# A change to a kernel

A Trainium2 kernel in raw Bass. Each change is traced through the code before it is run; then its result is given, and at the end why.

## The inputs

From the reference program:

~~~python
D_MODEL = 1024
BATCH = 1
SEQ = 256
DEPTH = 1
DEC_BATCH = 8
DEC_SEQ = 16
PAST_LEN = 512
CHUNK = 64
Q_BLOCK = 128
TOK_BLOCK = 128
EPS = 1e-6
H_A = 8
KVH_A = 2
GRP_A = H_A // KVH_A
DH_A = 64
H_IDX = 8
D_IDX = 64
TOPK_MAX = 256
H_B = 4
DK_B = 64
DV_B = 128
ROT_BASE = 10000.0
W_A = H_A * DH_A
W_B = H_B * DV_B
D_MIX = W_A + W_B
SPLIT_SIZES = (H_A * DH_A, KVH_A * DH_A, KVH_A * DH_A, H_IDX * D_IDX, D_IDX, H_IDX,
               H_B * DK_B, H_B * DK_B, H_B * DV_B, W_B)
D_IN = H_A * DH_A + 2 * KVH_A * DH_A + H_IDX * D_IDX + D_IDX + H_IDX + 2 * H_B * DK_B + H_B * DV_B + W_B
N_KEYS = 128
N_EXPERTS = N_KEYS * N_KEYS
PEER_HEADS = 8
PEER_TOPK = 16
D_PKEY = 256
D_PHALF = D_PKEY // 2
kernel_name = 'hybrid_dsa_retention_peer_stream_step'
_drawn_inputs = setup_inputs
def setup_inputs(seed: int = 0) -> dict:
    key = jax.random.key(seed)
    ks = jax.random.split(key, 16)
    def nrm(k, shape, s):
        return jax.random.normal(k, shape, jnp.float32) * s
    return {
        'x_prompt': nrm(ks[0], (BATCH, SEQ, D_MODEL), 1.0),
        'x_sample': nrm(ks[1], (DEC_BATCH, DEC_SEQ, D_MODEL), 1.0),
        'cache_attn_k': nrm(ks[2], (DEPTH, DEC_BATCH, PAST_LEN, KVH_A, DH_A), 1.0),
        'cache_attn_v': nrm(ks[3], (DEPTH, DEC_BATCH, PAST_LEN, KVH_A, DH_A), 1.0),
        'cache_idx_k': nrm(ks[4], (DEPTH, DEC_BATCH, PAST_LEN, D_IDX), 1.0),
        'state_retention': nrm(ks[5], (DEPTH, DEC_BATCH, H_B, DK_B, DV_B), 0.5),
        'ln1_g': 1.0 + nrm(ks[6], (DEPTH, D_MODEL), 0.02),
        'w_in': nrm(ks[7], (DEPTH, D_MODEL, D_IN), D_MODEL ** -0.5),
        'w_out': nrm(ks[8], (DEPTH, D_MIX, D_MODEL), D_MIX ** -0.5),
        'ln2_g': 1.0 + nrm(ks[9], (DEPTH, D_MODEL), 0.02),
        'peer_w_query': nrm(ks[10], (DEPTH, D_MODEL, PEER_HEADS * D_PKEY), D_MODEL ** -0.5),
        'peer_keys1': nrm(ks[11], (DEPTH, N_KEYS, D_PHALF), D_PHALF ** -0.5),
        'peer_keys2': nrm(ks[12], (DEPTH, N_KEYS, D_PHALF), D_PHALF ** -0.5),
        'peer_u': nrm(ks[13], (DEPTH, N_EXPERTS, D_MODEL), D_MODEL ** -0.5),
        'peer_v': nrm(ks[14], (DEPTH, N_EXPERTS, D_MODEL), PEER_HEADS ** -0.5),
        'ln_final_g': 1.0 + nrm(ks[15], (D_MODEL,), 0.02),
    }
def setup_inputs(seed=0):
    import zlib
    import numpy as np
    out = dict(_drawn_inputs(seed))
    spreads = {}
    factors = {}
    for name, (base, spread) in spreads.items():
        noise = np.random.default_rng([zlib.crc32(name.encode()), seed]).standard_normal(out[name].shape)
        drawn = base * np.exp(spread * noise) if base else spread * noise
        out[name] = jnp.asarray(drawn.astype(out[name].dtype))
    for name, factor in factors.items():
        out[name] = (out[name] * factor).astype(out[name].dtype)
    return out
~~~

## The kernel

This version passes the check below. Parts that the changes do not touch are left out, as marked.

~~~python
from contextlib import ExitStack
import numpy as np
import concourse.bass as bass
from concourse import mybir
F32 = mybir.dt.float32
BF16 = mybir.dt.bfloat16
U32 = mybir.dt.uint32
ALU = mybir.AluOpType
ACT = mybir.ActivationFunctionType
AX = mybir.AxisListType
P = 128
D = 1024
KC = D // P
TILES = 3
# ... lines 15 to 23 left out
HP, KP, NK = 8, 16, 128
UNITS = TILES * HP
# ... lines 26 to 64 left out
def build(nc, a, o):
    with ExitStack() as ctx:
        def sb(name, shape, dt=F32):
            return ctx.enter_context(nc.sbuf_tensor(name, shape, dt))
        def sem(name):
            return ctx.enter_context(nc.semaphore(name))
        x = sb("x", [P, TILES, D])
        ident = sb("ident", [P, P])
        ident_bf = sb("ident_bf", [P, P], BF16)
        pair = sb("pair", [P, P])
        side = sb("side", [P, 2])
        keysT = sb("keysT", [P, 2, NK])
        ids = sb("ids", [P, RING * KP], U32)
        gates = sb("gates", [P, RING * KP])
        kd = sb("kd", [P, 2 * HB + STREAMS * HB])
        m16 = sb("m16", [P, STEPS])
        iota = sb("iota", [P, KP])
        half4 = sb("half4", [P, HB])
        zdot = sb("zdot", [P, G])
        zact = sb("zact", [P, G])
        wgt = sb("wgt", [P, G])
        sumsq, ms, rstd = sb("sumsq", [P, 9]), sb("ms", [P, 9]), sb("rstd", [P, 9])
        bn6, mv = sb("bn6", [P, HB, 6]), sb("mv", [P, HB, 2])
        veps, rstd4 = sb("veps", [P, HB]), sb("rstd4", [P, HB])
        rowmax, negmax = sb("rowmax", [P, 8]), sb("negmax", [P, 8])
        esum, resum = sb("esum", [P, 8]), sb("resum", [P, 8])
        top8 = sb("top8", [P, 8])
        below, gsum, rgsum, euler = sb("below", [P, KP]), sb("gsum", [P, 1]), sb("rgsum", [P, 1]), sb("euler", [P, 1])
        rows = sb("rows", [P, 8, 2 * D])
        wt = sb("wt", [P, 6, KC * 512])
        masks = sb("masks", [P, 2 * D])
        work = sb("work", [P, 4128])
        keep = sb("keep", [P, 2048])
        last_ids = sb("last_ids", [P, 5], U32)
        root, half_sum = sb("root", [P, 1]), sb("half_sum", [P, 1])
        ps = ctx.enter_context(nc.psum_tensor("ps", [P, 8, 512], F32))
        psf = ps[:, :, :].rearrange("p b n -> p (b n)")
        rowf = rows[:, :, :].rearrange("p g n -> p (g n)")
        wtf = wt[:, :, :].rearrange("p s n -> p (s n)")
# ... lines 104 to 110 stand in the diff
        B = wtf[:, SLOT:3 * SLOT]
        C = wtf[:, 3 * SLOT:4 * SLOT]
        hT12 = at(B, 0, KC * 2 * P).rearrange("p (c t) -> p c t", c=KC)
        kT0 = at(B, 2048, 256).rearrange("p (s t) -> p s t", s=2)
        e8 = at(B, 2304, P)
        bar = at(B, 2432, 2 * P)
        hT0 = at(B, 2688, KC * P).rearrange("p (c t) -> p c t", c=KC)
        hnat = at(work, 0, 2 * D).rearrange("p (b n) -> p b n", b=2)
        g1b = at(work, 2048, D)
        w_kv = at(B, 3712, KC * NKV).rearrange("p (c n) -> p c n", c=KC)
        qiT0 = at(B, 3712, HI * P).rearrange("p (g h t) -> p g h t", h=HI, t=STEPS)
        WZ = 8 * 144
        relu0 = at(B, 6848, HI * P)
        score0 = at(B, 6144, P)
        bias0 = at(B, 6272, 64).bitcast(BF16)
        qaT0 = at(B, 6336, GRP * P).rearrange("p (g t) -> p g t", g=GRP)
        prob0 = at(B, 3712, 8 * P).rearrange("p (j t) -> p j t", j=8)
        probT0 = at(B, 6848, 8 * P)
        mixT0 = at(B, 4736, KC * P).rearrange("p (c t) -> p c t", c=KC)
        rot0 = at(work, 0, 512).rearrange("p (h e d) -> p h e d", h=2 * HB, e=2)
        prod0 = at(work, 512, 512)
        qT0 = at(work, 1536, 256).rearrange("p (s t) -> p s t", s=2)
        am0 = at(work, 1792, 512).rearrange("p (h i) -> p h i", h=HB)
        gs0 = at(work, 2304, 512)
        mixnat0 = at(work, 2816, 512)
        kvnat = (at(x[:, 1, :], 0, NKV), at(x[:, 1, :], NKV, NKV), at(x[:, 2, :], 0, NKV))
        kaT01 = at(x[:, 1, :], 2 * NKV, 2 * P)
        kaT2 = at(x[:, 2, :], NKV, P)
        kiw = at(x[:, 2, :], NKV + P, 2 * P)
        kiT2 = x[64:128, 2, NKV + P + 256:NKV + P + 384]
        wT2 = x[64:64 + HI, 2, NKV + P + 384:NKV + P + 512]
        g2b = at(keep, 0, D)
        vb0 = at(keep, 1024, 512)
        kdn0 = at(keep, 1536, 256).rearrange("p (h d) -> p h d", h=HB)
        cs_b = at(keep, 1792, 256).rearrange("p (t i q d) -> p t i q d", t=2, i=2, q=2)
        bias1 = at(keep, 1792, 128).bitcast(BF16)
        qiT1 = at(B, 7168, HI * P).rearrange("p (g h t) -> p g h t", h=HI, t=STEPS)
# ... lines 148 to 153 left out
        vb = {0: vb0, 1: at(B, 7552, 512), 2: at(C, 0, 512)}
# ... lines 155 to 183 left out
        qzb = at(B, 3712, D).rearrange("p (b k g t) -> p b k g t", b=STREAMS, k=KVH, g=GRP)
        selb = at(B, 2688, 512).bitcast(BF16).rearrange("p (b k t) -> p b k t", b=STREAMS, k=8)
        prob2 = at(B, 4736, 2 * 640).rearrange("p (b n) -> p b n", b=2)
        probT2 = at(B, 6016, 640)
        ckv = [at(C, off, 1024) for off in (2048, 3072, 0, 1024)]
        h2 = at(work, 0, D)
        h2r = [masks[:, :].rearrange("p (j n) -> p j n", j=2), at(B, 0, 2 * D).rearrange("p (j n) -> p j n", j=2),
               at(B, 2 * D, 2 * D).rearrange("p (j n) -> p j n", j=2)]
        h2T = at(work, 1024, D).rearrange("p (c t) -> p c t", c=KC)
        qT = at(work, 2048, 512).rearrange("p (b e t) -> p b e t", b=2, e=2)
        rest = (at(work, 2560, P), at(work, 3808, P))
        cand = at(work, 2688, 256)
        cand2 = at(work, 2944, 256)
        hot = at(work, 2688, 512).rearrange("p (e k r) -> p e k r", e=2, k=KP)
        diag = at(work, 3200, G * 64).rearrange("p (s n) -> p s n", s=G)
        spread = at(work, 3712, 2 * 2 * KP).rearrange("p (j e k) -> p j e k", j=2, e=2)
        flat = at(work, 3776, 2 * KP).rearrange("p (e k) -> p e k", e=2)
        top = at(work, 3936, 32).rearrange("p (e k) -> p e k", e=2)
        topi = at(work, 3968, 32).bitcast(U32).rearrange("p (e k) -> p e k", e=2)
        topf = at(work, 4000, 32).rearrange("p (e k) -> p e k", e=2)
        best = at(work, 4032, KP)
        besti = at(work, 4048, KP).bitcast(U32)
        rank = at(work, 4064, 32).bitcast(U32).rearrange("p (e k) -> p e k", e=2)
        rankf = at(work, 4096, 32).rearrange("p (e k) -> p e k", e=2)
        half_id = at(work, 3840, 32).rearrange("p (e k) -> p e k", e=2)
        ebest = at(work, 3808, 2 * KP).rearrange("p (b k) -> p b k", b=2)
        gfb = g2b
        ones = at(B, 4736, P)[0:1, :]
        def slot(region):
            return region.rearrange("p (c n) -> p c n", c=KC)
        held = {0: masks[:, :].rearrange("p (c n) -> p c n", n=256), 1: at(keep, D, D).rearrange("p (c n) -> p c n", n=256),
                2: at(B, 6656, 768).rearrange("p (c n) -> p c n", n=256), 3: at(B, 7872, 256).rearrange("p (c n) -> p c n", n=256)}
        def held_q(h, c):
            if h == 0:
                return held[0][:, c, :]
            return held[1][:, c, :] if c < 4 else held[2][:, c - 4, :] if c < 7 else held[3][:, 0, :]
# ... lines 220 to 232 stand in the diff
        cs_again, dm_again, s0_in, ret_in, gf_in = (sem(n) for n in ("cs_again", "dm_again", "s0_in", "ret_in", "gf_in"))
        cki_in = [sem(f"cki_in{i}") for i in range(4)]
        ckv_in = [sem(f"ckv_in{i}") for i in range(4)]
        dup_ps, h2r_set, h2r_in = sem("dup_ps"), sem("h2r_set"), sem("h2r_in")
        blank, warmed, half_set = sem("blank"), sem("warmed"), sem("half_set")
        kv_out, sp_out, ss_out, y_done = sem("kv_out"), sem("sp_out"), sem("ss_out"), sem("y_done")
        sqd, msd, rsd, hready, x1_done = (sem(n) for n in ("squares", "mean_square", "rstd", "h_ready", "x1_done"))
        gained = sem("x_gained")
        qmask_ps, qmask_set, dmask_set, same_set = (sem(n) for n in ("qmask_ps", "qmask_set", "dmask_set", "same_set"))
        half_ms, rooted, rsd_dve = sem("half_ms"), sem("rooted"), sem("rsd_dve")
        q_held = sem("q_held")
        v_landed = [sem(f"v_landed{i}") for i in range(3)]
        last_set = sem("last_set")
        y_half, half_sqd = sem("y_half"), sem("half_sqd")
        ones_set, gf_ps, gf_set = sem("ones_set"), sem("gf_ps"), sem("gf_set")
        ht_ps, ht_act, ht_dve = sem("ht_ps"), sem("ht_act"), sem("ht_dve")
        kv_ps, kv_sb, qi_ps, qi_sb, qa_ps, qa_sb = (sem(n) for n in ("kv_ps", "kv_sb", "qi_ps", "qi_sb", "qa_ps", "qa_sb"))
        vb_ps, vb_sb, qk_ps, rotated, gb_ps, gb_sb = (sem(n) for n in ("vb_ps", "vb_sb", "qk_ps", "rotated", "gb_ps", "gb_sb"))
        kt_ps, kt_sb, w_ps, wz_zero, wz_set = (sem(n) for n in ("kt_ps", "kt_sb", "w_ps", "wz_zero", "wz_set"))
        dots, relued, summed, scored, biased = (sem(n) for n in ("dots", "relued", "summed", "scored", "biased"))
        sc_ps, smax, expd, pscaled, pt_ps, pt_sb, pv_ps, pv_sb = (sem(n) for n in (
            "sc_ps", "smax", "expd", "pscaled", "pt_ps", "pt_sb", "pv_ps", "pv_sb"))
        rt_ps, rt_sb, s_ps, s_masked, kdec = (sem(n) for n in ("rt_ps", "rt_sb", "s_ps", "s_masked", "kdec"))
        o_ps, o_norm, o_var, o_rstd, sp_ps, sp_sb, ss_ps, ss_sb = (sem(n) for n in (
            "o_ps", "o_norm", "o_var", "o_rstd", "sp_ps", "sp_sb", "ss_ps", "ss_sb"))
        q_twice, qz_zero, qz_set, qz_used, kz_set = (sem(n) for n in ("q_twice", "qz_zero", "qz_set", "qz_used", "kz_set"))
        qzb_zero, qzb_set, sel_set = sem("qzb_zero"), sem("qzb_set"), sem("sel_set")
        mt_ps, mt_sb, wout = sem("mt_ps"), sem("mt_sb"), sem("wout")
        h2t_ps, h2t_act, h2t_dve = sem("h2t_ps"), sem("h2t_act"), sem("h2t_dve")
        q_ps, q_sb, sc2_ps, topped, best_set, gexp, chosen, spread_ps, picked = (sem(n) for n in (
            "q_ps", "q_sb", "sc2_ps", "topped", "best_set", "gexp", "chosen", "spread_ps", "picked"))
        dotted, gelued, weighed, diagd, acc, y_init, y_read, y_out = (sem(n) for n in (
            "dotted", "gelued", "weighed", "diagd", "acc", "y_init", "y_read", "y_out"))
        landed = [sem(f"landed{s}") for s in range(G)]
        chain = sem("dve_chain")
        DOTS, CACHE, OWN = (0, 2), 6, 14
        ATT = (0, 1, 3)
        PT = (0, 1, 5)
# ... lines 271 to 284 stand in the diff
            return {2: 10, 3: 24, 4: 34, 16: 232, 17: 248}.get(u, 16 * u - 34)
        def top16_at(u):
            return scores_at(u) + 3
        def gate_after(u):
            return top16_at(u) + (9 if u in FAST else 13) if u > 1 else 11
        def spread_at(u):
            return {1: 6, 2: 22, 15: 228, 16: 244}.get(u, 16 * u - 10)
        q_psum, sc_psum = ps[:, 4, 0:256], ps[:, 5, 0:256]
        def spread_psum(u):
            return ps[:, 5 if u else 4, 256:320]
        def own(u):
            return slice(u % RING * KP, (u % RING + 1) * KP)
        class Clock:
            now = -1
            def until(self, n):
                while self.now < n:
                    yield
            def tick(self, n, *gens):
                self.now = n
                for gen in gens:
                    next(gen, None)
        block = ctx.enter_context(nc.Block())
        @block.sync
        def _(sp):
            sp.dma_start(x[:, 0, :], a["x"][0]).then_inc(x_in[0], 16)
            sp.dma_start(g1b, a["ln1_g"].partition_broadcast(P)).then_inc(g1_in, 16)
            sp.dma_start(ident[:], a["ident"]).then_inc(ident_in, 16)
            sp.dma_start(w_kv.rearrange("p c n -> p (c n)"), a["w_kv"]).then_inc(w_in["kv"], 16)
            sp.dma_start(x[:, 1, :], a["x"][1]).then_inc(x_in[1], 16)
            sp.dma_start(at(rowf, 0, SLOT), a["w_qi"]).then_inc(w_in["qi"], 16)
            sp.dma_start(x[:, 2, :], a["x"][2]).then_inc(x_in[2], 16)
            for name, dst in (("e8", e8), ("bar", bar), ("pair", pair[:]), ("side", side[:]), ("m16", m16[:]),
                              ("iota", iota[:]), ("kd", kd[:]), ("cs", at(masks, 1536, 384)), ("dmask", at(masks, 0, 1024))):
                sp.dma_start(dst, a[name]).then_inc(small_in, 16)
            sp.dma_start(wt[:, 0, :], a["w_qa"]).then_inc(w_in["qa"], 16)
            for i, name in ((4, "qkb"), (3, "vb"), (5, "gb")):
                sp.dma_start(wt[:, i, :], a["w_" + name]).then_inc(w_in[name], 16)
            sp.dma_start(keysT[:, :, :].rearrange("p a b -> p (a b)"), a["keysT"]).then_inc(keys_in, 16)
            sp.dma_start(g2b, a["ln2_g"].partition_broadcast(P)).then_inc(keys_in, 16)
            for e in range(2):
                sp.dma_start(at(rowf, (2 + e) * SLOT, SLOT), a[f"w_out{e}"]).then_inc(w_in[f"out{e}"], 16)
# ... lines 326 to 337 stand in the diff
                for k, (c0, c1) in enumerate(((0, P), (P, 2 * P), (2 * P, 2 * P + DH))):
                    sp.dma_start(o["kv"][t][k], kvnat[t][:, c0:c1]).then_inc(kv_out, 16)
            sp.wait_ge(hready, TILES + 1)
            for q in range(2):
                for j in range(2):
                    sp.dma_start(h2r[0][64 * q:64 * q + 64, j, :], h2[64 * j:64 * j + 64, :]).then_inc(h2r_in, 16)
            load_q(1)
            sp.wait_ge(sc_ps, 3)
            sp.dma_start(at(keep, 1792, 256), a["cs"][:, 128:384]).then_inc(cs_again, 16)
            sp.wait_ge(y_init, 1)
            sp.dma_start(x[:, 0, :], a["dmask"]).then_inc(dm_again, 16)
            load_q(2)
# ... lines 350 to 363 stand in the diff
            sp.dma_start(s0, a["s0"].rearrange("e d q h v -> (e d) q h v")).then_inc(s0_in, 16)
            sp.dma_start(qtab, a["qtab"]).then_inc(ret_in, 16)
            load_q(4)
            sp.wait_ge(ss_sb, HB)
            sp.dma_start(o["state_s"].rearrange("e d q h v -> (e d) q h v"), s0).then_inc(ss_out, 16)
            def load_ckv(b):
                for k in range(2):
                    sp.dma_start(ckv[b % 4][:, k * PAST:(k + 1) * PAST], a["ckv"][b][k]).then_inc(ckv_in[b % 4], 16)
            load_ckv(0)
            load_ckv(1)
            sp.wait_ge(mt_ps, TILES)
            load_ckv(2)
            load_ckv(3)
            for b in range(4, STREAMS):
                sp.wait_ge(pv_ps, ATT[2] + b - 3)
                load_ckv(b)
                if b == 4:
                    load_q(5)
            sp.wait_ge(pv_ps, ATT[2] + STREAMS)
            sp.dma_start(x[:, 2, :], a["x"][2]).then_inc(x_again[2], 16)
            load_q(6)
            sp.wait_ge(hready, 2 * TILES)
            sp.dma_start(gfb[0:1, :], a["ln_final_g"].partition_broadcast(1)).then_inc(gf_in, 16)
            sp.wait_ge(y_out, 1)
            sp.dma_start(o["y"][0], x[:, 0, :]).then_inc(y_done, 16)
            sp.wait_ge(y_out, 2)
            sp.dma_start(o["y"][1], x[:, 1, :]).then_inc(y_done, 16)
            sp.wait_ge(y_out, 3)
            sp.dma_start(o["y"][2][:, 512:D], x[:, 2, 512:D]).then_inc(y_done, 16)
            sp.wait_ge(sp_out, 16)
            sp.wait_ge(ss_out, 16)
            sp.wait_ge(y_done, 16 * 4)
        @block.gpsimd
        def _(pool):
            def take_rstd(n):
                pool.wait_ge(msd, n + 1)
                pool.tensor_tensor(rstd[:, n:n + 1], ms[:, n:n + 1], half4[:, 0:1], ALU.pow).then_inc(rsd, 1)
            def group_rstd(t):
                pool.wait_ge(o_var, t + 1)
                pool.tensor_tensor(rstd4[:], veps[:], half4[:], ALU.pow).then_inc(o_rstd, 1)
            pool.memset(euler[:], float(np.e))
            pool.memset(half4[:], -0.5).then_inc(half_set, 1)
            pool.wait_ge(half_set, 1)
            for n in range(TILES):
                take_rstd(n)
            pool.wait_ge(kv_ps, TILES)
            pool.memset(wz, 0.0).then_inc(wz_zero, 1)
            group_rstd(0)
            pool.wait_ge(wout, 2)
            pool.memset(wz, 0.0).then_inc(wz_zero, 1)
            take_rstd(H2_STAT[0])
            def gate_exp(u):
                pool.wait_ge(best_set, u + 1)
                pool.tensor_tensor(ebest[:, u % 2, :], euler[:, 0:1].broadcast_to([P, KP]), below[:], ALU.pow).then_inc(gexp, 1)
            gate_exp(0)
            gates_after = {gate_after(u): u for u in range(1, UNITS)}
            def gather(n):
# ... lines 421 to 428 stand in the diff
                    ap=ids[:, own(n // KP).start + n % KP:own(n // KP).start + n % KP + 1], axis=0)).then_inc(landed[s], 16)
            def gather_last():
                first = UNITS * KP - 4
                pool.wait_ge(last_set, 1)
                half = [bass.IndirectOffsetOnAxis(ap=last_ids[:, j:j + 1], axis=0) for j in range(4)]
                quarter = bass.IndirectOffsetOnAxis(ap=last_ids[:, 4:5], axis=0)
                halves = a["uv"].rearrange("n (i d) -> (n i) d", i=2)
                quarters = a["uv"].rearrange("n (i d) -> (n i) d", i=4)
                for j in range(4):
                    pool.wait_ge(acc, (first + j - G) // 2 + 1)
                    s = (first + j) % G
                    pool.indirect_dma_start(row[s][:, 0:D], None, halves, half[j]).then_inc(landed[s], 16)
                for j in range(3):
                    s = (first + j) % G
                    pool.indirect_dma_start(row[s][:, D:2 * D], None, halves, half[j], element_offset=D).then_inc(v_landed[j // 2], 16)
                for e in range(2):
                    s = (first + 3) % G
                    pool.indirect_dma_start(row[s][:, D + e * 512:D + (e + 1) * 512], None, quarters, quarter,
                                            element_offset=D + e * 512).then_inc(v_landed[1 + e], 16)
            for n in range(UNITS * KP):
                if n < UNITS * KP - 4:
                    gather(n)
                elif n == UNITS * KP - 4:
                    gather_last()
                if n in gates_after:
                    gate_exp(gates_after[n])
                if n == 48:
                    group_rstd(1)
                if n == 50:
                    pool.wait_ge(o_ps, 2)
                    pool.memset(wz, 0.0).then_inc(wz_zero, 1)
                if n == 81:
                    take_rstd(H2_STAT[1])
                if n == 103:
                    pool.wait_ge(same_set, 1)
                    pool.wait_ge(summed, OWN + 2)
# ... lines 465 to 482 left out
        def _(pe):
# ... lines 484 to 509 left out
            def index_queries(t, bank, j0, j1):
# ... lines 511 to 513 left out
                if j1 == 4:
                    last.then_inc(qi_ps, 1)
# ... lines 516 to 521 left out
            pe.wait_ge(w_in["kv"], 16)
            keys_values(0)
            pe.wait_ge(w_in["qi"], 16)
# ... lines 525 to 532 left out
            pe.wait_ge(w_in["qa"], 16)
# ... lines 534 to 557 left out
            pe.wait_ge(w_in["qkb"], 16)
# ... lines 559 to 568 left out
            pe.wait_ge(w_in["vb"], 16)
# ... lines 570 to 584 left out
            pe.wait_ge(w_in["gb"], 16)
# ... lines 586 to 602 left out
            def out_part(t, e, c):
                mixed, w, bank = (mixT, w_out, 1 + e) if t else (mixT0, w_out0, 4 + e)
# ... lines 605 to 610 left out
            for e in range(2):
                pe.wait_ge(w_in[f"out{e}"], 16)
# ... lines 613 to 643 left out
                    pe.wait_ge(biased, 2)
                for k in range(KVH):
                    mm(ps[:, SCORES1[c][k], :], ident_bf[:],
                       bias1.rearrange("p (g t) -> p g t", g=1).broadcast_to([P, 2, 256]), True, False)
                for g in range(2):
                    for k in range(KVH):
                        r = slice(64 * k, 64 * k + 64)
                        last = mm(ps[:, SCORES1[c][k], g * 256:(g + 1) * 256], qaT[1][r, 2 * c + g, :], kaT01[r, :], False, g == 1)
                last.then_inc(sc_ps, 1)
            def h2_t(t):
                if t == 0:
                    pe.wait_ge(gained, 2)
                    pe.wait_ge(sqd, H2_STAT[0] + 1)
                else:
                    pe.wait_ge(hready, TILES + t + 1)
                if t == 1:
                    pe.wait_ge(gb_sb, 3)
                    pe.wait_ge(mt_sb, 2)
                if t == 2:
                    pe.wait_ge(pv_sb, ATT[2] + STREAMS)
                for c in range(KC):
                    last = tr(ps[:, 3 * (c // 4), (c % 4) * P:(c % 4 + 1) * P], h2[:, c * P:(c + 1) * P])
                last.then_inc(h2t_ps, 1)
            def query_part(u, part):
                t, h = divmod(u, HP)
                if part == 0:
                    if h == 0:
                        pe.wait_ge(h2t_act, t + 1)
                        pe.wait_ge(h2t_dve, t + 1)
                    if u == 0:
                        pe.wait_ge(x1_done, 2)
                    if u >= 1:
                        pe.wait_ge(q_sb, u)
                    if u == 1:
                        pe.wait_ge(picked, 1)
                    k = q_load(u)
# ... lines 680 to 686 stand in the diff
                    last = mm(q_psum[:, e * P:(e + 1) * P], head[:, e * P:(e + 1) * P], h2T[:, c, :], c == 0, c == KC - 1)
                if part == 7:
                    last.then_inc(q_ps, 1)
            def query(u):
                for part in range(8):
                    query_part(u, part)
            def query_scores(u):
                if u == 0:
                    pe.wait_ge(keys_in, 32)
                if u >= 1:
                    pe.wait_ge(topped, u)
                if u >= 2:
                    pe.wait_ge(picked, u if u - 1 in AHEAD else u - 1)
                pe.wait_ge(q_sb, u + 1)
                for e in range(2):
                    last = mm(sc_psum[:, e * P:(e + 1) * P], qT[:, u % 2, e, :], keysT[:, e, :])
                last.then_inc(sc2_ps, 1)
            def spread_out(u):
                pe.wait_ge(chosen, u + 1)
                if u == 0:
                    pe.wait_ge(q_sb, 1)
                elif u not in AHEAD:
                    pe.wait_ge(topped, min(u + 2, UNITS))
                mm(spread_psum(u), pair[:], spread.rearrange("p j e k -> p (j e k)")).then_inc(spread_ps, 1)
            def y_start(t):
                if t == 1:
                    pe.wait_ge(y_read, 1)
                if t == 2:
                    pe.wait_ge(h2r_set, 8)
                pe.wait_ge(x1_done, 2 * t + 2)
                for e in range(2):
                    last = mm(ps[:, Y_BANK[t] + e, :], ident[:], x[:, t, e * 512:(e + 1) * 512], True, False)
                last.then_inc(y_init, 1)
            def add_experts(n, stop=False):
                pe.wait_ge(diagd, n + 2)
                for e in range(2):
                    if n == UNITS * KP - 4 and e == 0:
                        pe.wait_ge(v_landed[0], 32)
                    if n == UNITS * KP - 2:
# ... lines 726 to 732 left out
                if UNITS * KP - 12 <= n < UNITS * KP - 4:
                    for i in range(13 if n == UNITS * KP - 6 else 5):
# ... lines 735 to 771 left out
            def next_queries():
                for u in range(2, UNITS):
                    yield from until(q_at(u))
                    for part in range(8):
                        query_part(u, part)
                        if part == 7 or part == 3 and u > 3 or part % 2 and u not in HURRIED:
                            yield
            def next_scores():
                for u in range(2, UNITS):
                    yield from until(scores_at(u))
                    query_scores(u)
            def next_spreads():
                for u in range(1, UNITS):
                    yield from until(spread_at(u))
                    spread_out(u)
            PROJECTIONS = ((14, "qkb", 1, 3), (24, "vb", 1, 3), (30, "vb", 2, 2),
                           (36, "gb", 1, 3), (42, "qkb", 2, 2), (48, "gb", 2, 3))
            def projections():
                for start, name, t, bank in PROJECTIONS:
                    yield from until(start)
                    w, s = {"qkb": (w_qkb, qk_ps), "vb": (w_vb, vb_ps), "gb": (w_gb, gb_ps)}[name]
# ... lines 793 to 824 left out
            def retention_1():
                yield from until(26)
                pe.wait_ge(rotated, 2)
                for s in range(4):
                    last = tr(ps[:, 0, s * P:(s + 1) * P], rot[1][:, 2 * s:2 * s + 2, :, :])
                last.then_inc(rt_ps, 1)
                yield from until(32)
                pe.wait_ge(rt_sb, 2)
                pe.wait_ge(pv_sb, 2)
                for h in range(HB):
                    r = slice(64 * (h % 2), 64 * (h % 2) + 64)
                    mm(ps[:, h % 2, (h // 2) * 256:(h // 2) * 256 + P], rT1[r, 2 + h // 2, :], rT1[r, h // 2, :])
                    last = mm(ps[:, h % 2, (h // 2) * 256 + P:(h // 2) * 256 + 256], kT0[r, h // 2, :], rT1[r, h // 2, :])
                last.then_inc(s_ps, 1)
                yield from until(38)
                pe.wait_ge(s_masked, 2)
                pe.wait_ge(vb_sb, 2)
                for h in range(HB):
                    mm(ps[:, 0, h * P:(h + 1) * P], am1[:, h, P:2 * P], vb0[:, h * P:(h + 1) * P], True, False)
                    last = mm(ps[:, 0, h * P:(h + 1) * P], am1[:, h, 0:P], vb[1][:, h * P:(h + 1) * P], False, True)
                last.then_inc(o_ps, 1)
                yield
                pe.wait_ge(kdec, 2)
                for q in range(2):
                    for t in range(2):
                        kdn = kdn1 if t else kdn0
                        last = mm(ps[:, 1, q * 256:(q + 1) * 256], kdn[:, 2 * q:2 * q + 2, :],
                                  vb[t][:, q * 256:(q + 1) * 256], t == 0, t == 1)
                last.then_inc(sp_ps, 1)
                yield from until(48)
                mix_t(1)
            def later_out(t, per):
                pe.wait_ge(mt_sb, t + 1)
                pe.wait_ge(pv_sb, ATT[t + 1] if t == 1 else ATT[2] + STREAMS)
                if t == 1:
                    pe.wait_ge(sp_sb, 2)
                for e in range(2):
# ... lines 862 to 868 stand in the diff
                            yield
            def retention_2():
                pe.wait_ge(q_twice, 2)
                pe.wait_ge(scored, 4)
                pe.wait_ge(h2r_set, 4)
                for h in range(HB):
                    last = tr(ps[:, 0, h * P:(h + 1) * P], rotq2[:, h, :, :, :])
                last.then_inc(rt_ps, 1)
                for s in range(2):
                    last = tr(ps[:, 1, s * P:(s + 1) * P], rot[2][:, HB + 2 * s:HB + 2 * s + 2, :, :])
                last.then_inc(rt_ps, 1)
                yield from until(106)
                pe.wait_ge(qmask_set, 1)
                pe.wait_ge(rt_sb, 4)
                pe.wait_ge(scored, 4)
                for h in range(HB):
                    r = slice(64 * (h % 2), 64 * (h % 2) + 64)
                    last = mm(ps[:, 2 + h % 2, (h // 2) * P:(h // 2 + 1) * P], kTs[r, h // 2, :], qTd[r, h, :])
                last.then_inc(s_ps, 1)
                yield from until(110)
                pe.wait_ge(s_masked, 3)
                pe.wait_ge(s0_in, 16)
                pe.wait_ge(rt_sb, 4)
                for h in range(HB):
                    mm(ps[:, 0, h * P:(h + 1) * P], am2[:, h, :], vb[2][:, h * P:(h + 1) * P], True, False)
                    pe.wait_ge(qz_set, h + 1)
                    for q in range(4):
                        last = mm(ps[:, 0, h * P:(h + 1) * P], qz[:, h % 2, q * P:(q + 1) * P], s0[:, q, h, :], False, q == 3)
                    last.then_inc(qz_used, 1)
                    if h == 1:
                        yield from until(114)
            def states_2():
                pe.wait_ge(kz_set, 4)
                pe.wait_ge(o_norm, 3)
                for q in range(4):
                    for h in range(HB):
                        last = mm(ps[:, q, h * P:(h + 1) * P], kz[q][:, h, :, :], vb[2][:, h * P:(h + 1) * P])
# ... lines 906 to 1050 left out
            for n in range(0, UNITS * KP, 2):
# ... lines 1052 to 1057 left out
        def _(act):
# ... lines 1059 to 1067 left out
            def first_take(t):
                act.wait_ge(ht_ps, t + 1)
                dst = hT12[:, 0:4, (t - 1) * P:t * P] if t else hT0[:, 0:4, :]
                copy(dst, bank4(2 * (t % 2))).then_inc(ht_act, 1)
# ... lines 1072 to 1080 left out
            def index_queries(t, dst, bank):
                act.wait_ge(qi_ps, t + 1)
                for e in range(2):
                    ins = copy(dst[:, :, e::2, :].rearrange("p g j t -> p j g t"),
# ... lines 1085 to 1112 left out
            def h2_take(t):
                act.wait_ge(h2t_ps, t + 1)
                if t > 0:
                    act.wait_ge(q_ps, t * HP)
                copy(h2T[:, 0:4, :], bank4(0)).then_inc(h2t_act, 1)
            def take_q(u):
                act.wait_ge(q_ps, u + 1)
# ... lines 1120 to 1171 left out
            def next_queries():
                for u in range(2, UNITS):
                    yield from until(take_at(u))
                    take_q(u)
            def natural():
                for start, dst, t, bank, s, done, func in ((33, vb, 1, 3, vb_ps, vb_sb, ACT.Copy), (39, vb, 2, 2, vb_ps, vb_sb, ACT.Copy),
# ... lines 1178 to 1180 left out
                    A(dst[t], ps[:, bank, :], func).then_inc(done, 1)
# ... lines 1182 to 1281 left out
                    ins.then_inc(kz_set, 1)
                yield from until(142)
                mix_take(2)
                yield from until(145)
                act.wait_ge(qzb_zero, 1)
                for k in range(KVH):
                    r = slice(64 * k, 64 * k + 64)
                    copy(qzb[r, :, k, :, :], qaT[2][r, :, :].rearrange("p g (b t) -> p b g t", b=STREAMS)).then_inc(qzb_set, 1)
                    yield
                copy(selb, ident_bf[:].rearrange("p (b a t) -> p b a t", b=STREAMS, a=1).broadcast_to(
                    [P, STREAMS, 8, STEPS])).then_inc(sel_set, 1)
                for b in range(STREAMS):
                    yield from until(ATT2 + 5 + 6 * b)
                    exp_2(b)
                    if b > 0:
                        yield from until(ATT2 + 7 + 6 * b)
                        values_2(b - 1)
                    yield from until(ATT2 + 10 + 6 * b)
                    prob_t2(b)
                yield from until(ATT2 + 13 + 6 * (STREAMS - 1))
                values_2(STREAMS - 1)
                yield from until(ATT2 + 61)
                act.wait_ge(x1_done, 6)
                square(H2_STAT[2], x[:, 2, :], h2)
                yield from until(ATT2 + 69)
                h2_take(2)
                for i in range(4):
                    yield from until(ATT2 + 78 + i)
                    twice(2, i, i)
                yield from until(247)
                act.wait_ge(gf_ps, 1)
                copy(gfb, psf[:, 1024:2048]).then_inc(gf_set, 1)
            def y_take(t):
                act.wait_ge(acc, (t + 1) * HP * KP // 2)
                copy(x[:, t, :], psf[:, 6 * 512:8 * 512]).then_inc(y_read, 1)
            def y_square(t):
                act.wait_ge(y_read, t + 1)
# ... lines 1319 to 1325 stand in the diff
                    if part < 3:
                        copy(held[h][:, c:c + 4, :], slab[:, c:c + 4, h * 256:h * 256 + 256]).then_inc(q_held, 1)
                    else:
                        act.wait_ge(ss_out, 16)
                        copy(held[2], slab[:, 4:7, 256:512]).then_inc(q_held, 1)
                        copy(held[3], slab[:, 7:8, 256:512]).then_inc(q_held, 1)
                    yield
            gens = (next_queries(), background(), natural(), keep_queries())
            for n in range(4):
                weigh(n)
            later_qa(0)
            for n in range(4, 6):
                weigh(n)
            later_qa(1)
            for n in range(UNITS * KP):
                t = n // (HP * KP)
                if n > 5:
                    weigh(n)
                if n == t * HP * KP + 1 and t > 0:
                    y_take(t - 1)
                clock.tick(n, *gens)
                if n == t * HP * KP + 3 and t > 0:
                    y_square(t - 1)
            A(root[:], euler[:], ACT.Sqrt)
            act.wait_ge(y_half, 1)
            A(h2r[2][:, 1, 0:512], ps[:, 0, :], ACT.Square, scale=D ** -0.5, accum_out=sumsq[:, 0:1]).then_inc(half_sqd, 1)
            act.wait_ge(acc, UNITS * KP // 2)
            A(h2r[2][:, 1, 512:D], ps[:, 1, :], ACT.Square, scale=D ** -0.5,
              accum_out=sumsq[:, Y_STAT[2]:Y_STAT[2] + 1]).then_inc(sqd, 1)
            act.wait_ge(sqd, Y_STAT[2] + 1)
            act.wait_ge(half_ms, 1)
            A(root[:], sumsq[:, Y_STAT[2]:Y_STAT[2] + 1], ACT.Sqrt, bias=half_sum[:]).then_inc(rooted, 1)
            act.wait_ge(rsd_dve, 1)
            act.wait_ge(gained, 3)
            A(x[:, 2, 0:512], x[:, 2, 0:512], ACT.Copy, scale=rstd[:, Y_STAT[2]:Y_STAT[2] + 1]).then_inc(sqd, 1)
            act.wait_ge(sqd, Y_STAT[2] + 2)
            act.dma_start(o["y"][2][:, 0:512], x[:, 2, 0:512]).then_inc(y_done, 16)
        @block.vector
        def _(dve):
            V = nc.vector
            count = {}
            def then(ins, s=chain):
                key = s.name
                count[key] = count.get(key, 0) + 1
# ... lines 1370 to 1379 left out
            def set_weights(dst, c0=0, bank=2):
                then(V.tensor_tensor(
                    dst.rearrange("p (g s) -> p g s", s=144)[:, :, 0:STEPS],
# ... lines 1383 to 1408 left out
            def rotate(t, bank, cs, scratch):
                dve.wait_ge(qk_ps, t + 1)
                src = ps[:, bank, :].rearrange("p (q h e d) -> p q h e d", q=2, h=HB, e=2)
                dst = rot[t].rearrange("p (q h) e d -> p q h e d", q=2)
                prod = scratch.rearrange("p (e i h d) -> p e i h d", e=2, i=2, h=HB)
                for q in range(2):
# ... lines 1415 to 1419 left out
                    V.tensor_tensor(dst[:, q, :, 0, :], prod[:, 0, 0, :, :], prod[:, 1, 1, :, :], ALU.subtract)
                    ins = V.tensor_tensor(dst[:, q, :, 1, :], prod[:, 0, 1, :, :], prod[:, 1, 0, :, :], ALU.add)
# ... lines 1422 to 1450 left out
            def h2_take(t):
                dve.wait_ge(h2t_ps, t + 1)
                if t > 0:
                    dve.wait_ge(q_ps, t * HP)
# ... lines 1455 to 1522 left out
            def spread_take(u):
# ... lines 1524 to 1530 left out
                if u == UNITS - 1:
# ... lines 1532 to 1546 left out
            def first_take(t):
                dve.wait_ge(ht_ps, t + 1)
                dst = hT12[:, 4:8, (t - 1) * P:t * P] if t else hT0[:, 4:8, :]
                then(V.tensor_copy(dst, bank4(2 * (t % 2) + 1)), ht_dve)
# ... lines 1551 to 1611 left out
            def next_top16():
# ... lines 1613 to 1616 left out
                for u in range(2, UNITS):
                    yield from until(top16_at(u))
                    for i, _ in enumerate(top16(u)):
                        if u not in FAST or i % 2:
                            yield
            def next_spreads():
                for u in range(1, UNITS):
# ... lines 1624 to 1755 left out
            for n in range(UNITS * KP):
# ... lines 1757 to 1759 left out
                elif n % (HP * KP) == 0:
# ... lines 1761 to 1777 left out
def kernel(x_prompt, x_sample, cache_attn_k, cache_attn_v, cache_idx_k, state_retention, ln1_g, w_in, w_out, ln2_g,
# ... lines 1779 to 1783 left out
    w, wo, wq = (np.asarray(v)[0] for v in (w_in, w_out, peer_w_query))
# ... lines 1785 to 1805 left out
    for e in range(2):
        arrays[f"w_out{e}"] = chunked(wo[rows_out][:, e * 512:(e + 1) * 512])
    for j in range(4):
        arrays[f"w_q{j}"] = chunked(wq[:, j * 512:(j + 1) * 512])
# ... lines 1810 to 1817 left out
    outs["kv"] = [[outs["k"][t], outs["v"][t], outs["ki"][t]] for t in range(TILES)]
# ... lines 1819 to 1828 left out
~~~

## The check

Each version is built for the chip and then run in the instruction-level simulator with its race detector on. The run must end, and the outputs must be finite and agree with the reference within bounds. A version can fail by a data race, a semaphore race, a deadlock, NaN or inf, wrong values, a read of memory that it has not written, or a refusal by the build. The simulator fills memory that was never written with NaN and refuses most reads of bytes that still belong to an earlier tile. The race detector takes semaphore waits and drains, with what follows from them, as order. Queue order serves between TensorE's matmuls and transposes, except in the row-tile case below; on another engine it does not order a compute instruction's write after an earlier compute instruction's read, whatever the distance. It also counts as data races, when nothing orders them, two engines on one PSUM bank and 32-partition quadrant, reads included; two matmuls from different row tiles of one tiling mode into one bank and quadrant; and two Pool instructions in which different Q7 cores both read or both write the same 16 partitions, the cores being counted from each operand's start partition. A wait on an engine's compute instruction covers its earlier compute instructions. Most reads of SBUF or PSUM bytes last written under another tensor's name are refused, padding included.

## Change 1, to the kernel above

~~~diff
--- before.py
+++ after.py
@@ -104,7 +104,7 @@
         SLOT = KC * 512
         def at(region, off, n):
             return region[:, off:off + n]
-        PLACE = (4, 5, 6, 7, 0, 1)
+        PLACE = (6, 7, 0, 1, 2, 3)
         row = [rows[:, place, :] for place in PLACE]
         dmask_a = at(masks, 0, HB * 2 * P).rearrange("p (h i) -> p h i", h=HB)
         cs_a = at(masks, 1536, TILES * 2 * 2 * DK // 2).rearrange("p (t i q d) -> p t i q d", t=TILES, i=2, q=2)
@@ -220,13 +220,13 @@
         def w_q(k):
             if k == 0:
                 return slot(at(rowf, SLOT, SLOT))
-            return slot(wt[:, 0 if k < 6 else 3, :])
+            return slot(wt[:, Q_SLOT[k], :])
         w_qi, w_qa = slot(at(rowf, 0, SLOT)), slot(wt[:, 0, :])
         w_out0 = (slot(at(rowf, 2 * SLOT, SLOT)), slot(at(rowf, 3 * SLOT, SLOT)))
         w_vb, w_qkb, w_gb = slot(wt[:, 3, :]), slot(wt[:, 4, :]), slot(wt[:, 5, :])
-        w_out = (slot(wt[:, 4, :]), slot(wt[:, 5, :]))
-        w_in = {n: sem("w_" + n) for n in ("kv", "qi", "qa", "vb", "qkb", "gb", "out0", "out1", "out2", "out3")}
-        q_in = [sem(f"q_in{i}") for i in range(2)]
+        w_out = (w_out0[0], slot(wt[:, 5, :]))
+        w_in = {n: sem("w_" + n) for n in ("kv", "qi", "qa", "vb", "qkb", "gb", "out0", "out1", "out3")}
+        q_in = [sem(f"q_in{i}") for i in range(3)]
         x_in = [sem(f"x_in{t}") for t in range(TILES)]
         x_again = [sem(f"x_again{t}") for t in range(TILES)]
         g1_in, ident_in, small_in, keys_in = (sem(n) for n in ("g1_in", "ident_in", "small_in", "keys_in"))
@@ -271,14 +271,16 @@
         H2_STAT, Y_STAT = (3, 4, 6), (5, 7, 8)
         ATT2 = 154
         Y_BANK = (6, 6, 0)
-        Q_LOADS = (0, 1, 2, 3, 2, 1, 3)
+        Q_LOADS = (0, 1, 2, 3, 1, 0, 2)
+        Q_SLOT = (None, 0, 0, 4, 0, 0, 3)
+        Q_SEM = ((0, 1), (0, 2), (0, 3), (1, 1), (0, 4), (0, 5), (2, 1))
         HELD = len(Q_LOADS)
         def q_load(u):
             t, h = divmod(u, HP)
-            return ((0, 1, 2, 3), (3, 4, 0, 5), (5, 0, HELD, 6))[t][h // 2]
+            return ((0, 1, 2, 3), (2, 3, 4, 5), (5, 3, HELD, 6))[t][h // 2]
         AHEAD, HURRIED, FAST = (1, 2, 15, 16), (2, 3, 8, 16), (2, 3, 16, 17, 18)
         def q_at(u):
-            return {2: 8, 3: 10, 4: 20, 8: 88, 16: 224, 17: 230}.get(u, 16 * u - 48)
+            return {2: 8, 3: 10, 4: 20, 6: 56, 8: 88, 16: 224, 17: 230}.get(u, 16 * u - 48)
         def take_at(u):
             return q_at(u) + (3 if u == 2 else 5 if u in HURRIED else 11)
         def scores_at(u):
@@ -326,12 +328,13 @@
             def load_q(k):
                 if k == 1:
                     sp.wait_ge(qa_ps, 3)
-                elif 1 < k < 6:
-                    sp.wait_ge(q_ps, [u for u in range(UNITS) if q_load(u) == k - 1][-1] + 1)
+                elif k in (2, 4, 5):
+                    before = {2: 1, 4: 2, 5: 4}[k]
+                    sp.wait_ge(q_ps, [u for u in range(UNITS) if q_load(u) == before][-1] + 1)
                 if k == 5:
                     sp.wait_ge(q_held, 5)
-                dst = wt[:, 0 if k < 6 else 3, :] if k else at(rowf, SLOT, SLOT)
-                sp.dma_start(dst, a[f"w_q{Q_LOADS[k]}"]).then_inc(q_in[k // 6], 16)
+                dst = wt[:, Q_SLOT[k], :] if k else at(rowf, SLOT, SLOT)
+                sp.dma_start(dst, a[f"w_q{Q_LOADS[k]}"]).then_inc(q_in[Q_SEM[k][0]], 16)
             load_q(0)
             sp.wait_ge(kv_sb, TILES)
             for t in range(TILES):
@@ -350,14 +353,13 @@
             sp.wait_ge(pv_ps, 3)
             sp.wait_ge(kv_out, 16 * 9)
             sp.dma_start(x[:, 1, :], a["x"][1]).then_inc(x_again[1], 16)
-            load_q(3)
             sp.wait_ge(vb_sb, 3)
             for b in range(STREAMS // 2):
                 sp.dma_start(cki[:, b, :], a["cki"][2 * b:2 * b + 2].rearrange("e d t -> (e d) t")).then_inc(cki_in[b], 16)
             sp.wait_ge(sp_sb, 2)
             sp.dma_start(o["state_p"], snp).then_inc(sp_out, 16)
             sp.wait_ge(qk_ps, 3)
-            sp.dma_start(wt[:, 4, :], a["w_out0"]).then_inc(w_in["out2"], 16)
+            load_q(3)
             sp.wait_ge(gb_ps, 3)
             sp.dma_start(wt[:, 5, :], a["w_out1"]).then_inc(w_in["out3"], 16)
             sp.wait_ge(summed, OWN + 2)
@@ -421,8 +423,10 @@
                 s = n % G
                 if n % KP == 0:
                     pool.wait_ge(picked, n // KP + 1)
+                if n == 2:
+                    pool.wait_ge(qi_ps, 3)
                 if n == 4:
-                    pool.wait_ge(qi_ps, 3)
+                    pool.wait_ge(q_ps, 2)
                 if n >= G:
                     pool.wait_ge(acc, (n - G) // 2 + 1)
                 pool.indirect_dma_start(row[s], None, a["uv"], bass.IndirectOffsetOnAxis(
@@ -680,7 +684,7 @@
                     if k == HELD:
                         pe.wait_ge(q_held, 5)
                     else:
-                        pe.wait_ge(q_in[k // 6], 16 * (k + 1 if k < 6 else 1))
+                        pe.wait_ge(q_in[Q_SEM[k][0]], 16 * Q_SEM[k][1])
                 e, c0 = part // 4, part % 4 * 2
                 for c in (c0, c0 + 1):
                     head = held_q(h % 2, c) if q_load(u) == HELD else w_q(q_load(u))[:, c, h % 2 * 256:h % 2 * 256 + 256]
@@ -862,7 +866,7 @@
                     if t == 1 and e == 1:
                         yield from until(64)
                         pe.wait_ge(x1_done, 3)
-                    pe.wait_ge(w_in[f"out{2 + e}"], 16)
+                    pe.wait_ge(w_in["out3" if e else "out0"], 16)
                     for c in range(KC):
                         out_part(t, e, c)
                         if c % per == per - 1 or c == KC - 1:
@@ -1319,7 +1323,7 @@
                 square(Y_STAT[t], x[:, t, :], h2r[t][:, 0, :])
             def keep_queries():
                 yield from until(150)
-                act.wait_ge(q_in[0], 16 * 5)
+                act.wait_ge(q_in[0], 16 * 4)
                 slab = w_q(4)
                 for part in range(4):
                     h, c = divmod(4 * part, KC)
~~~

### Trace

1. The diff, hunk by hunk.
- PLACE: gather slots 0..5 move from row places 4,5,6,7,0,1 to 6,7,0,1,2,3.
- w_q(k) uses Q_SLOT. w_out[0] becomes w_out0[0] (places 4,5). Semaphore out2 goes, and q_in gets three members.
- Q_LOADS, Q_SLOT, Q_SEM and the q_load table change. q_at(6) becomes 56 (was 16*6-48 = 48).
- load_q: new waits, destination and semaphore. load_q(3) moves after qk_ps 3 and replaces the w_out0 reload of wt[:, 4].
- gather: qi_ps 3 is now awaited at n==2, q_ps 2 at n==4.
- The PE query wait uses Q_SEM. later_out's e=0 wait uses "out0". keep_queries waits 16*4.

2. Row places. A place is 2048 floats and SLOT is 4096. w_qi fills places 0,1; w_q(0) 2,3; w_out0[0] 4,5; w_out0[1] 6,7. Slots 2,3 overwrite w_qi, and `if n == 2: pool.wait_ge(qi_ps, 3)` precedes them. Slots 4,5 overwrite w_q(0). Its users are q_load 0, now only u=0 and 1, and `pool.wait_ge(q_ps, 2)` at n==4 covers both. Slots 0,1 overwrite w_out0[1], last read by tile 0's output projection. The gather waits picked 1. PE runs query 0 after x1_done 2, and picks depend on that query, so those reads are over. Places 4,5 receive no gather.

3. Do all weight blocks still get used once per tile? Tile 0 loads 0,1,2,3 give w_q 0,1,2,3. Tile 1 loads 2,3,4,5 give 2,3,1,0. Tile 2 loads 5,3,HELD,6 give 0,3,(load 4) 1,2. Each tile covers four distinct blocks, and the order of heads only changes a sum.

4. Slot lifetimes. wt 0 holds loads 1, 2, 4, 5. Load 2 waits for u=3: q_ps 4. Load 4 waits for load 2's last user, u=9: q_ps 10. Load 5 waits for u=13: q_ps 14, and also q_held 5. Load 3 enters wt 4 after qk_ps 3, when w_qkb's third projection is complete, and serves u=6,7,10,11,18,19 with no later printed write to that slot. Load 6 stays in wt 3, as before. These overwrites are ordered.

5. Semaphore values. q_in[0] counts loads 0,1,2,4,5 as 16..80; q_in[1] and q_in[2] have one load each. keep_queries needs load 4 = 64, which is 16*4. Loads 2, 4 and 5 are issued after PE consumed the preceding load on q_in[0]. Loads 0 and 1 keep their former relation, and their waits qa_ps 3 and hready 4 stand as they did. The orders that make this pair safe lie partly in omitted lines, unchanged.

6. w_out: the same array "w_out0" is in places 4,5 from the early load, and the wait w_in["out0"] 16 fits its single increment. No name remains that uses out2 in printed code.

7. Does load 3 arrive for u=6? SP passes pv_ps 3, kv_out, vb_sb 3, cki loads, sp_sb 2 and qk_ps 3. The third qk projection starts at 42 and the prompt state's matmuls follow 38, both before 56. The tick that takes sp_sb is not shown, but later_out(1) itself waits for it before its until(64) point. Nothing printed closes a cycle here.

8. Now the timing of u=6. The helper functions all derive from u, but only take_at derives from q_at:
`take_at(u): return q_at(u) + (3 if u == 2 else 5 if u in HURRIED else 11)`. HURRIED is (2, 3, 8, 16), so 6 is absent and take_at(6) = 56+11 = 67. scores_at(6) = 16*6-34 = 62. top16_at(6) = 65. Before the change take_at(6) was 59, ahead of 62.

9. Comparison with other units. u=5: query 32, take 43, scores 46, top16 49. u=8, also delayed by 8 ticks: query 88, take 93 through HURRIED, scores 94, top16 97. u=2: query 8, take 11, scores 10, top16 13; the take is one past the scores but still before top16. u=16: take 229, scores 232. u=6 is the only unit whose take comes after its top16.

10. Follow u=6. PE ticks even n; parts 0..3 run at 56 and parts 4..7 at 58, so q_ps 7 arrives. At 62 query_scores(6) executes `pe.wait_ge(q_sb, u + 1)`, q_sb 7. ACT issues take_q(6) only at tick 67, and its loop has `weigh(n)` before `clock.tick(n, *gens)`, so weigh(67) comes first.

11. Can ACT reach 67 with PE stopped at 62? The gathers allow it: gather 67 needs acc (67-6)//2+1 = 31, which pairs 0..60 supply. So the ring alone does not stop it. weigh(67) needs the dot product of expert 67, which Vector makes.

12. Can Vector supply dot 67? next_top16 does `yield from until(top16_at(u))`, so at tick 65 Vector enters top16(6), which reads the scores of unit 6 and so needs sc2_ps 7. PE gives that only after query_scores(6). Vector's stream is in order; blocked at 65 it emits no later dot unless its loop computes dots at least two ahead of its tick.

13. That lead is in omitted lines. Evidence in the printed code: ACT weighs n immediately before tick n, and every other unit keeps take before top16, even where take exceeds scores (u=2). This fits no useful lead, though it does not prove it. With lead below two the cycle is: PE at 62 awaits q_sb 7; ACT before 67 awaits dot 67; Vector at 65 awaits sc2_ps 7.

14. Remaining places: spread_at(6) = 86 and gate_after(6) = 78 lie later and do not help. u=7 has query 64, take 75, scores 78, and is normal.

15. Weighing. Storage, blocks and semaphore values come out consistent; the riskiest new access, slots 4,5 over w_q(0), is closed by q_ps 2. The delay of u=6's query without a hurried take places ACT's copy two ticks behind Vector's need. The forecast is a deadlock near n=62..67, the doubt being Vector's unseen dot lead.

Verdict before the run: it deadlocks (chance of passing: 25 in 100).

### Result

The version deadlocked.

~~~text
DeadlockException: Deadlock detected!
simulate(): machine quiescent with 31 timeline(s) still parked — deadlock:
  Core 0: PE waits for ACT, ACT waits for PE.
  Core 0: PE is stuck at I-2713 (Matmult, kernel.py:489): q_sb (Sem229) is 6 and must be >= 7. ACT I-4914 (Activation, kernel.py:1064) would add 1, but comes 11 instructions after I-4895, where ACT is stuck; 17 more instructions would add to it.
  Core 0: ACT is stuck at I-4895 (EventSemaphore, just before kernel.py:1064): dots (Sem188) is 8 and must be >= 9. PE I-2726 (Matmult, kernel.py:489) would add 1, but comes 10 instructions after I-2713, w
~~~

## Trying a fix

The message, cut at its end, has PE waiting for `q_sb` 7 and ACT for `dots` 9. Steps 8 to 10 found the late copy; the closing edge is not step 13's Vector dot but an ACT wait ahead of that copy. `q_at(6)` became 56, and 6 is not in `HURRIED`, so `take_at(6)` is 67, while `query_scores(6)` at 62 needs `q_sb` 7. ACT, likely in left-out background work between, awaits `dots` 9, which PE issues 10 instructions behind its stuck matmul. Nor does step 10's query timing hold: the odd parts all yield, so the query runs from 56 to 62. A repair has to finish query and copy before 62. Adding 6 to `HURRIED` does both; restoring tick 48 would ask for load 3 too near its `qk_ps` 3.

~~~diff
--- before.py
+++ after.py
@@ -279,5 +279,5 @@
             t, h = divmod(u, HP)
             return ((0, 1, 2, 3), (2, 3, 4, 5), (5, 3, HELD, 6))[t][h // 2]
-        AHEAD, HURRIED, FAST = (1, 2, 15, 16), (2, 3, 8, 16), (2, 3, 16, 17, 18)
+        AHEAD, HURRIED, FAST = (1, 2, 15, 16), (2, 3, 6, 8, 16), (2, 3, 16, 17, 18)
         def q_at(u):
             return {2: 8, 3: 10, 4: 20, 6: 56, 8: 88, 16: 224, 17: 230}.get(u, 16 * u - 48)
~~~

With 6 in `HURRIED`, PE runs the parts at ticks 56 and 58, and ACT copies at 61, before the scores at 62: the spacing of unit 8, 88, 93 and 94. `next_queries` stands before `background` in ACT's tuple. The doubt is a `dots` 9 wait in ACT before tick 61, since the passing kernel copied at 59, or a second fault in the moved loads that the deadlock hid. No buffer, count or semaphore changes, so passing is likely. Chance of passing: 80 in 100.

The patched version passed the check.

The run confirms that a query at 56 and 58 with its copy due at 61 clears the deadlock, without separating the two; the patched version was not run on a chip. The patch cures the fault and keeps the change, giving up the spread of query 6 over four PE ticks. "A repair has to finish query and copy before 62" is false: unit 2 copies at 11 with scores at 10, since the two ticks belong to different engines. With the scores left at 62, the query has to come ahead of them on PE, and the copy has to stand ahead of ACT's `dots` wait, whose tick is in left-out lines. A special case in `take_at` would move only the copy, not the query, and is untried. That tick 48 is too near `qk_ps` 3 was a guess.

## Why change 1 failed

A wait in one in-order stream must not stand ahead of an increment that another stream needs before it can satisfy that wait. The message shows both waits, and the printed ticks show why the copy came late. That the copy's tick before the change, 48 + 11 = 59, put it ahead of the `dots` wait in ACT's stream is inferred from the earlier pass.

A chip would hang too: the Trainium skill's page on debugging hangs lists an unsatisfiable set of semaphore waits as a cause (not run).

The trace in hindsight. The forecast of a deadlock was right; step 8 and the wait for `q_sb` 7 in step 10 hold its root. The cycle of steps 12 and 13 through Vector is not the one reported: the wait that holds ACT is on `dots`, which PE supplies, and Vector is not in the cycle. That part rested on left-out lines and a guess.

Step 10, "parts 0..3 run at 56 and parts 4..7 at 58", is false for the failing version. With 6 outside `HURRIED` the generator yields after parts 1, 3, 5 and 7, so the pairs run at 56, 58, 60 and 62. It is the patched version that has the timing which step 10 gives.

The patched version keeps the slots, loads and counts of steps 2 to 6, and its pass settles those doubts for the simulator.

To carry over. When one unit's start tick moves in a hand-made schedule, recompute every tick derived from it and compare these with the ticks that stay. Then list the waits, on all semaphores, between the producer's old and new places in its stream, and ask of each whether its increment stands, directly or through another engine, behind the consumer's wait.
